# A change to a kernel

A Trainium2 kernel in raw Bass. Each change is traced through the code before it is run; then its result is given, and at the end why.

## The inputs

From the reference program:

~~~python
D_MODEL = 1024
BATCH = 1
SEQ = 512
DEPTH = 1
MEM_LEN = 256
FOX_HEADS = 8
FOX_HEAD_DIM = 64
DSA_HEADS = 8
DSA_HEAD_DIM = 64
IDX_HEADS = 8
IDX_DIM = 64
MEM_HEADS = 4
MEM_HEAD_DIM = 128
BRANCH_WIDTH = 512
N_BRANCHES = 3
D_FF = 2816
ROPE_THETA = 10000.0
Q_BLOCK = 128
TOPK_MAX = 256
EPS = 1e-6
SPLIT_SIZES = (
    BRANCH_WIDTH, BRANCH_WIDTH, BRANCH_WIDTH,
    FOX_HEADS,
    BRANCH_WIDTH, DSA_HEAD_DIM, DSA_HEAD_DIM,
    IDX_HEADS * IDX_DIM, IDX_DIM, IDX_HEADS,
    BRANCH_WIDTH,
    N_BRANCHES * D_MODEL,
)
SPLIT_POINTS = tuple(int(v) for v in np.cumsum(SPLIT_SIZES)[:-1])
D_IN = int(sum(SPLIT_SIZES))
HEAD_DIM = 64
N_HEADS_A = 8
N_KV_A = 2
N_HEADS_B = 8
N_KV_B = 2
WIDTH_A = N_HEADS_A * HEAD_DIM
WIDTH_B = N_HEADS_B * HEAD_DIM
MIX_WIDTH = WIDTH_A + WIDTH_B
WINDOW = 128
GRID_W = 64
D_FF_2 = ((8 * D_MODEL + 3 * 256 - 1) // (3 * 256)) * 256
IN_COLS = (N_HEADS_A + 2 * N_KV_A + N_HEADS_B + 2 * N_KV_B) * HEAD_DIM
def setup_inputs(seed=0):
    out = dict(first_inputs(seed))
    for name, value in second_inputs(seed + 1).items():
        if name != "x":
            out[name + "_2"] = value
    return out
def setup_inputs(seed=0):
    import zlib
    import numpy as np
    out = dict(_drawn_inputs(seed))
    spreads = {}
    factors = {'ffn1_norm': 3.6,
     'mix_norm': 3.261,
     'mem_norm': 8.0,
     'fox_q_norm': 8.0,
     'fox_k_norm': 8.0,
     'dsa_q_norm': 8.0,
     'dsa_k_norm': 8.0,
     'mem_q_norm': 8.0,
     'mem_k_norm': 8.0,
     'ffn2_norm': 5.041,
     'sink_b_2': 64.0,
     'norm_mix_pre_2': 7.77,
     'q_norm_a_2': 8.0,
     'k_norm_a_2': 8.0,
     'group_norm_a_2': 8.0,
     'group_norm_b_2': 8.0,
     'norm_mix_post_2': 8.0,
     'norm_ffn_pre_2': 8.0,
     'norm_ffn_post_2': 8.0}
    for name, (base, spread) in spreads.items():
        noise = np.random.default_rng([zlib.crc32(name.encode()), seed]).standard_normal(out[name].shape)
        drawn = base * np.exp(spread * noise) if base else spread * noise
        out[name] = __import__('jax').numpy.asarray(drawn.astype(out[name].dtype))
    for name, factor in factors.items():
        out[name] = (out[name] * factor).astype(out[name].dtype)
    return out
~~~

## The kernel

This version passes the check below. Parts that the changes do not touch are left out, as marked.

~~~python
from contextlib import ExitStack
import concourse.bass as bass
from concourse import mybir
ALU = mybir.AluOpType
ACT = mybir.ActivationFunctionType
AX = mybir.AxisListType
F32 = mybir.dt.float32
F32R = mybir.dt.float32r
I32 = mybir.dt.int32
P = 128
D = 1024
S = 512
MEM = 256
FF = 2816
HD = 64
KC = D // P
FT = FF // P
TT = S // P
# ... lines 19 to 33 left out
(G_F1, G_MIX, G_MEM, G_F2, G_PRE2, G_GN, G_POST2, G_FPRE2, G_FPOST2) = range(0, 72, 8)
G_FQ, G_FK, G_DQ, G_DK, G_MQ, G_MK, G_QA, G_KA, G_BF = range(72, 81)
N_GAIN = 82
C_ID, C_ONE, C_BLK, C_ROT, C_CAUSAL, C_UP, C_LOW, C_FREQ, C_SIGN = (
# ... lines 38 to 41 left out
U_PREP = U_DN1 + FT
# ... lines 43 to 45 left out
U_BR = U_GATE + 24
# ... lines 47 to 50 left out
U_WO2 = U_B2 + 12
U_GU3 = U_WO2 + 8
U_DN3 = U_GU3 + 2 * FT
N_UNITS = U_DN3 + FT
RAW = 4
SPL = 2
def two_blocks(nc, t, out):
    ctx = ExitStack()
    with ctx:
        def sem(name):
            return ctx.enter_context(nc.semaphore(name))
        top = [(nc.sbuf_base + 63) // 64 * 64]
        def at(name, shape, addr, dt=F32):
            return nc.alloc_sbuf_tensor_at(name, shape, dt, offset=addr)
# ... lines 65 to 74 left out
        w_hi = place("w_hi", [P, SPL, D], F32R)
        w_lo = place("w_lo", [P, SPL, D], F32R)
        hT = place("hT", [P, KC, S])
# ... lines 78 to 80 left out
        gain = place("gain", [P, N_GAIN + 2])
# ... lines 82 to 94 left out
        W = [work[:, i, :] for i in range(10)]
# ... lines 96 to 98 left out
        ones = const[:, C_ONE:C_ONE + P]
# ... lines 100 to 102 left out
        u_at = base
        u_hi = at("u_hi", [P, KC, S], u_at, F32R)
        u_lo = at("u_lo", [P, KC, S], u_at + 16384, F32R)
# ... lines 106 to 109 left out
        a_at = o_at
# ... lines 111 to 141 left out
        MASKED_K = tiles("k0h", "k0l", "k1h", "k1l")
# ... lines 143 to 170 left out
        o2T = at("o2T", [P, KC, S], a_at)
        tab2 = at("tab2", [P, 4, S], a_at + 16384)
        b2a = a_at + 24576
        ast, b2a = lay("a_", b2a, MASKED_K + values_of(TT, 3 * HD))
        bst, b2a = lay("b_", b2a, MASKED_K + values_of(TT, 3 * HD))
        p2, e_at = lay("p2_", u_at, (("ph", [P, TT * S]), ("pl", [P, TT * S])))
        assert e_at <= o_at
        ast |= p2
        bst |= p2
        ast["off"] = bst["off"] = SPREAD
        qa2, qb2 = [], []
        for i in range(4):
            for name, q in (("a", qa2), ("b", qb2)):
                q.append((at(f"q2{name}h{i}", [P, S], b2a, F32R), at(f"q2{name}l{i}", [P, S], b2a + 2048, F32R)))
                b2a += 4096
        raw_a = at("raw_a", [P, 3, S], b2a)
# ... lines 187 to 192 stand in the diff
        c_dram = nc.dram_tensor("forget_sums", (2, HEADS, S), F32, kind="Internal").ap()
# ... lines 194 to 200 stand in the diff
        ld_const, ld_gain, ld_x, ld_pos, ld_mem, ld_tab, ld_sink, ld_c = (
            sem(n) for n in ("ld_const", "ld_gain", "ld_x", "ld_pos", "ld_mem", "ld_tab", "ld_sink",
                             "ld_c"))
        stored = [sem("stored0"), sem("stored1")]
        gain_zero, gain_t, gain_ready, const_r, xt_done, x_ready, trig, trig_a = (
            sem(n) for n in ("gain_zero", "gain_t", "gain_ready", "const_r", "xt_done", "x_ready", "trig",
                             "trig_a"))
        n_sq, n_acc, n_std, n_rec, n_t, n_hi, n_lo = (
            sem("n_" + n) for n in ("sq", "acc", "std", "rec", "t", "hi", "lo"))
        f_gate, f_up, f_silu, f_prod, f_hi, f_lo, f_tile, f_out = (
            sem("f_" + n) for n in ("gate", "up", "silu", "prod", "hi", "lo", "tile", "out"))
        h_sq, h_raw, h_sum, h_std, h_rec, h_out = (
            sem("h_" + n) for n in ("sq", "raw", "sum", "std", "rec", "out"))
        r_raw, r_rot, r_cos, r_sin, r_out = (sem("r_" + n) for n in ("raw", "rot", "cos", "sin", "out"))
        s_hi, s_lo = sem("s_hi"), sem("s_lo")
        v_raw, v_t = sem("v_raw"), sem("v_t")
        a_s, a_max, a_neg, a_shift, a_t, a_e, a_pl, a_pv, a_o, a_den, a_rec, a_out = (
            sem("a_" + n) for n in ("s", "max", "neg", "shift", "t", "e", "pl", "pv", "o", "den", "rec", "out"))
        iw_t, iw_ready, fg, fg_a, c_ready, c_one = (
            sem(n) for n in ("iw_t", "iw_ready", "fg", "fg_a", "c_ready", "c_one"))
        ix_s, ix_relu, ix_acc, tk_max, tk_rep, tk_mask = (
            sem(n) for n in ("ix_s", "ix_relu", "ix_acc", "tk_max", "tk_rep", "tk_mask"))
        g_sig, o_split_hi, o_split, b_mul, b_add, b_hi, b_lo, res = (
            sem(n) for n in ("g_sig", "o_split_hi", "o_split", "b_mul", "b_add", "b_hi", "b_lo", "res"))
        mt_done, m_ready, ot_done, o_ready_a, o_ready_b = (
            sem(n) for n in ("mt_done", "m_ready", "ot_done", "o_ready_a", "o_ready_b"))
# ... lines 227 to 234 left out
        def _(sp):
# ... lines 236 to 255 left out
            def ffn(u0, gate, up, down):
# ... lines 257 to 266 left out
                def rows(j, k):
                    slot = (d0 + k) % RAW
# ... lines 269 to 277 left out
            slot = U_PREP % RAW
# ... lines 279 to 291 left out
            for mp in range(4):
                for place, n in enumerate(BRANCH_ORDER):
                    k = 3 * mp + place
                    slot = (U_BR + k) % RAW
                    unit(U_BR + k, slot, raw_as(slot, 4), cols(t["w_branch"][0, n], mp * 2 * P, 2 * P))
            def w_out(u0, w):
                with sp.Fori(0, 2) as i:
                    for k in range(4):
                        panel(u0 + 4 * i + k, (u0 + k) % RAW, w, (4 * i + k) * P)
# ... lines 301 to 303 left out
            for p in range(12):
                slot = (U_B2 + p) % RAW
                j, ab = p // 2 - 1, p % 2
                if j < 0 or j == 4:
                    panel(U_B2 + p, slot, w2, (KA, KB, VA, VB)[p % 2 + 2 * (j == 4)])
                else:
                    a = (QA, QB)[ab] + j * HD
                    halves(U_B2 + p, slot, w2, (0, a), (HD, a + 4 * HD), HD)
            for m in range(KC):
                slot = (U_WO2 + m) % RAW
                sp.wait_ge(split_ready, U_WO2 + m - RAW + 1)
                for ab in range(2):
                    for e in range(2):
                        rows = t["w_out_2"][0][512 * ab + 256 * e:512 * ab + 256 * (e + 1), m * P:(m + 1) * P]
                        sp.dma_start(raw_as(slot, KC)[HALVES[e], 4 * ab:4 * ab + 4, :],
                                     rows.rearrange("(j r) n -> r j n", r=HD)).then_inc(raw_loaded[slot], 16)
            ffn(U_GU3, t["w_gate_2"][0], t["w_up_2"][0], t["w_down_2"][0])
            for i in range(TT):
                sp.wait_ge(o_ready_a, i + 1)
                sp.wait_ge(o_ready_b, i + 1)
                sp.dma_start(out[0, i * P:(i + 1) * P, :], out_tok[:, i % 2, :]).then_inc(stored[i % 2], 16)
# ... lines 325 to 331 stand in the diff
        RR_PREP, RR_MEM, RR_FOX, RR_B2 = 0, 2, 6, 10
        S_MEM, S_FOX, S_IDX, S_DSA, S_B2 = 0, 12, 24, 29, 35
        VR_PREP, VR_MEM, VR_FOX, VR_B2 = 0, 1, 5, 9
# ... lines 335 to 341 stand in the diff
            return 0, qt + 1
        def window(qt):
            return max(0, qt - 1), min(TT, qt + 2)
        def whole(qt):
            return 0, TT
# ... lines 347 to 358 left out
        def steps_of(heads):
            steps = []
            n = 0
            for h, job in enumerate(heads):
                nk = job["keys"](TT - 1)[1]
                for kb in range(nk):
                    steps.append((h, kb, kb, len(steps), n))
                    n += 1
                if job["sink"] is not None:
                    steps.append((h, nk, None, len(steps), n))
            return steps
        def last_step(steps, h):
            return max(x[3] for x in steps if x[0] == h and x[2] is not None)
# ... lines 372 to 407 left out
        KEY_A, KEY_B = 1, 0
        V_A, V_B, LAST_B, LAST_A = 8, 11, 9, 10
        b2_heads = []
        for j in range(4):
            for job in pair(ast, whole, q=qa2[j]):
# ... lines 413 to 418 stand in the diff
        PV_LAG = 2
        @block.gpsimd
        def _(pool):
            loaded_value, used_value = pool.alloc_register("loaded_value"), pool.alloc_register("used_value")
            def value(reg, v):
# ... lines 424 to 427 left out
            def split(u, k, count):
                first = isinstance(u, int) and u < SPL
                loaded = value(loaded_value, count)
                used = value(used_value, u - SPL + 1)
                pool.wait_ge(raw_loaded[k], 16)
                pool.wait_ge(raw_loaded[k], loaded)
                if not first:
                    pool.wait_ge(unit_done, used)
                s = k % SPL
                pool.tensor_scalar(w_hi[:, s, :], raw[:, k, :], 1.0, 1.0, ALU.mult, ALU.mult).then_inc(hi_done, 1)
                pool.wait_ge(hi_done, u + 1)
                pool.tensor_tensor(w_lo[:, s, :], raw[:, k, :], w_hi[:, s, :].bitcast(F32),
                                   ALU.subtract).then_inc(split_ready, 1)
# ... lines 441 to 448 left out
            def run(a, b):
                while a < b and a % RAW:
                    one(a)
                    a += 1
                if a < b - RAW:
                    n = (b - a) // RAW
                    with pool.Fori(0, n) as i:
                        for k in range(RAW):
                            split(RAW * i + (a + k), k, 16 * i + landed(a + k))
                    a += RAW * n
                for u in range(a, b):
                    one(u)
            def b2_low_parts():
                t0, b0 = A_B2[1], A_B2[2]
                for h, i, kb, t, b in steps_of(b2_heads):
                    if kb is None:
                        continue
                    job = b2_heads[h]
# ... lines 467 to 470 left out
                    pool.tensor_tensor(job["st"]["pl"][:, at_p], prob[b % 3][:, c],
                                       job["st"]["ph"][:, at_p].bitcast(F32), ALU.subtract).then_inc(a_pl, 1)
            for u in range(RAW):
                one(u)
            run(RAW, U_PREP)
            for u in range(U_PREP, U_MEM):
                one(u)
            run(U_MEM, U_B2)
# ... lines 479 to 487 stand in the diff
                slot = per[0] if per else 0
                pe.wait_ge(split_ready, u + 1)
                for c in range(KC):
                    if before:
                        before(c)
                    wh = w_hi[:, slot, c * P:(c + 1) * P]
                    wl = w_lo[:, slot, c * P:(c + 1) * P]
                    pe.matmul(outs[:, 0:n], wh, rhs_hi[:, c, :], start=(c == 0), stop=False)
                    pe.matmul(outs[:, 0:n], wh, rhs_lo[:, c, :], start=False, stop=False)
                    last = pe.matmul(outs[:, 0:n], wl, rhs_hi[:, c, :], start=False, stop=(c == KC - 1))
                last.then_inc(unit_done, 1)
            def panel(u, slot, b, rhs, before=None):
                unit_mm(u, bank[b], rhs[0], rhs[1], per=(slot,), before=before)
            def amid(c0, *steps):
                def before(c):
                    if c == c0:
                        for step in steps:
                            step()
                return before
            U = (u_hi, u_lo)
            def sum_chunk(ni, c, b, n=S, per=KC):
                pe.wait_ge(n_sq, ni * KC + c + 1)
                pe.matmul(bank[b][:, 0:n], ones, W[c % 2][:, 0:n], start=(c % per == 0),
# ... lines 511 to 517 stand in the diff
                    sum_chunk(ni, c, c // per, n, per)
            def norm_wait(ni):
                def before(c):
                    pe.wait_ge(n_lo, SPLITS[ni] * KC + c + 1)
                return before
            def ffn(fi, u0, ni):
                def two(it, first):
                    for k in range(2):
# ... lines 526 to 530 left out
                        if first:
                            hook = amid(7 if ni == N_F1 else 1, lambda: sum_total(ni, SUM_BANK)) if k else norm_wait(ni)
# ... lines 533 to 540 left out
                def down(j, slot, start, stop):
                    pe.wait_ge(split_ready, d0 + j + 1)
                    pe.wait_ge(f_lo, fi * FT + j + 1)
                    for m in (4, 5, 6, 7, 0, 1, 2, 3):
                        if start and m == 0:
                            pe.wait_ge(f_up, fi * FT + FT)
                        wh = w_hi[:, slot, m * P:(m + 1) * P]
                        wl = w_lo[:, slot, m * P:(m + 1) * P]
# ... lines 549 to 551 left out
                    last.then_inc(unit_done, 1)
# ... lines 553 to 557 left out
                pe.wait_ge(split_ready, d0 + FT - 1)
# ... lines 559 to 561 left out
                for m, k in order:
# ... lines 563 to 566 left out
                    wh = w_hi[:, k, m * P:(m + 1) * P]
                    wl = w_lo[:, k, m * P:(m + 1) * P]
# ... lines 569 to 585 left out
            def attend(done, heads, part="all", hooks={}):
# ... lines 587 to 809 left out
            def branches(it, first):
                for kk in range(6):
                    k = 6 * it + kk
                    n = BRANCH_ORDER[kk % 3]
                    slot = kk % SPL
# ... lines 815 to 831 left out
            def w_out(u0, rhs, r0, before=None, later=None):
                for i in range(2):
                    for k in range(4):
                        if i:
                            pe.wait_ge(res, r0 + k + 1)
                        m = 4 * i + k
                        panel(u0 + m, k % SPL, k, rhs, before if m == 0 else later(m) if later else None)
# ... lines 839 to 842 left out
            def mixer_in():
# ... lines 844 to 853 left out
                def turn_a(j):
                    pe.wait_ge(h_out, H_B2 + j + 1)
                    if j:
                        pe.wait_ge(r_out, R_B2 + 2 * j)
                    rotate(7, raw_a[:, j % 3, :])
                def first_key(c):
                    if c == 0:
                        pe.wait_ge(f_out, KC + 3)
                    norm_wait(N_PRE)(c)
# ... lines 863 to 868 left out
                pe.wait_ge(n_std, N_PRE + 1)
                panel(u + 3, 1, 5, U, amid(1, lambda: sum_a(0)))
                def hooks(p):
# ... lines 872 to 877 left out
                    else:
                        at_c = {6: lambda: turn_a(j)}
                    if p == 11:
                        at_c[5] = lambda: (pe.wait_ge(r_out, R_B2 + 9), attend(A_B2, b2_heads, part="first"))
                        at_c[7] = lambda: (pe.wait_ge(h_std, H_B2 + 5), values(VR_B2, 6, W[0]))
                    return lambda c: at_c[c]() if c in at_c else None
                for p in range(4, 12):
                    j = (p - 4) // 2
                    if p % 2 == 0:
                        pe.wait_ge(qa_raw, j + 1)
                    else:
                        pe.wait_ge(r_raw, RR_B2 + j + 1)
                    panel(u + p, p % SPL, 2 + p % 4, U, hooks(p))
                attend(A_B2, b2_heads, part="rest", hooks={
# ... lines 892 to 901 stand in the diff
            pe.wait_ge(n_std, N_FPOST + 2)
            pe.wait_ge(x_ready, 3 * KC)
            for i in range(TT):
                if i >= 2:
                    pe.wait_ge(o_ready_a, i - 1)
                    pe.wait_ge(o_ready_b, i - 1)
                for half in range(2):
                    for c in range(4):
                        last = pe.transpose(bank[2 * (i % 2) + half][:, c * P:(c + 1) * P],
                                            hT[:, 4 * half + c, i * P:(i + 1) * P], ident)
                    last.then_inc(ot_done, 1)
        @block.scalar
        def _(act):
            def copy(out_, in_, s, **kw):
                act.activation(out_, in_, ACT.Copy, **kw).then_inc(s, 1)
            def load_root():
                act.activation(root_one[:, 0:1], ones[:, 0:1], ACT.Sqrt)
            def squares(ni, src, ready, n=S):
                for c in range(KC):
                    ready(c)
                    if ni * KC + c >= 2:
                        act.wait_ge(n_acc, ni * KC + c - 1)
                    act.activation(W[c % 2][:, 0:n], src[:, c, :], ACT.Square).then_inc(n_sq, 1)
                load_root()
            def norm_std(ni, n=S, groups=1, b=0):
                act.wait_ge(n_acc, ni * KC + KC)
                for g in range(groups):
                    act.activation(W[2 + g][:, 0:n], bank[b + g][:, 0:n], ACT.Sqrt, scale=groups / D, bias=EPS).then_inc(n_std, 1)
            def norm_hi(ni, dst, n=S):
# ... lines 931 to 941 stand in the diff
                    if eager:
                        square(c)
                if not eager:
                    for c in range(KC):
                        square(c)
                load_root()
                norm_std(ni, b=b)
# ... lines 949 to 965 left out
            def head_square(i, u, b, sq, rw, n=S):
                act.wait_ge(unit_done, u + 1)
                act.activation(sq[:, 0:n], bank[b][:, 0:n], ACT.Square).then_inc(h_sq, 1)
                copy(rw[:, 0:n], bank[b][:, 0:n], h_raw)
            def head_std(i, b, sq, width, n=S):
                act.wait_ge(h_sum, i + 1)
                act.activation(sq[:, 0:n], bank[b][:, 0:n], ACT.Sqrt, scale=1.0 / width, bias=EPS).then_inc(h_std, 1)
            def raw_copy(u, b, dst):
                act.wait_ge(unit_done, u + 1)
                copy(dst, bank[b][:], r_raw)
            def value_copy(u, b, dst, n=S):
                act.wait_ge(unit_done, u + 1)
                copy(dst[:, 0:n], bank[b][:, 0:n], v_raw)
            def attend(done, heads, put, hooks={}):
                s0, t0, b0, h0, g0 = done
                steps = steps_of(heads)
                def exps(h, i, kb, t, b):
                    job = heads[h]
                    o = bank[T_BANKS[t % 3]]
                    act.wait_ge(a_t, t0 + t + 1)
                    if kb is None:
                        r, k = job["rows"], job["sink"]
                        act.activation(sink_e[r], o[r, :], ACT.Exp, bias=sink[r, k:k + 1]).then_inc(a_e, 1)
                        return
                    nk = job["keys"](TT - 1)[1]
                    q0, q1 = q_blocks(job["keys"], kb)
                    c = slice(q0 * P, q1 * P)
                    if b >= nk:
                        act.wait_ge(a_pv, b0 + b - nk + 1)
                    n, at_p = (q1 - q0) * P, job["st"]["off"][kb]
                    act.activation(job["st"]["ph"][:, at_p:at_p + n], o[:, 0:n], ACT.Exp)
                    if b >= 3:
                        act.wait_ge(a_pl, b0 + b - 2)
                    act.activation(prob[b % 3][:, c], o[:, 0:(q1 - q0) * P], ACT.Exp).then_inc(a_e, 1)
                def output(h):
                    job = heads[h]
                    r, o = job["rows"], bank[O_BANKS[h % 2]]
                    act.wait_ge(a_pv, b0 + last_block(steps, h))
                    size = group(heads)
                    if h % size == 0 and not (isinstance(g0, int) and g0 + h == 0):
                        act.wait_ge(a_rec, g0 + h // size)
                    act.activation(put(r, h // size), o[r, :], ACT.Copy)
                    act.activation(den[r], bank[DEN_BANK][:] if job["den"] is None else o[job["den"], :],
                                   ACT.Copy).then_inc(a_o, 1)
                ends = {last_step(steps, h): h for h in range(len(heads))}
                for x in range(len(steps) + PV_LAG + 1):
                    if x in hooks:
                        hooks[x]()
                    if x < len(steps):
                        exps(*steps[x])
                    if x - PV_LAG - 1 in ends:
                        output(ends[x - PV_LAG - 1])
# ... lines 1018 to 1021 left out
            def value_high(vt, b, st):
                act.wait_ge(v_t, vt + 1)
                for e in range(2):
                    last = act.activation(st["vh"][:, :, 2 * e * HD:(2 * e + 1) * HD],
                                          bank[b][:].rearrange("p (k n) -> p k n", k=TT)[:, :, e * HD:(e + 1) * HD],
                                          ACT.Copy)
                last.then_inc(s_hi, 1)
# ... lines 1029 to 1180 left out
            gained_hi(N_F2, G_F2, lambda c: act.wait_ge(res, c + 1))
# ... lines 1182 to 1184 left out
            def mixer_in():
                def square_a(j):
                    act.wait_ge(qa_raw, j + 1)
                    if j >= 2:
                        act.wait_ge(h_out, H_B2 + j - 1)
                    act.activation(W[7 + 2 * (j % 2)], raw_a[:, j % 3, :], ACT.Square).then_inc(h_sq, 1)
                def std_a(j):
                    head_std(H_B2 + j, 6, W[7 + 2 * (j % 2)], HD)
                def copy_b(j):
                    if j >= 2:
                        act.wait_ge(s_lo, S_B2 + 2 * (j - 2) + 1)
                    raw_copy(U_B2 + 2 * j + 1, (3, 5)[j % 2], raw_b[:, j % 2, :])
                def high_a(j):
                    act.wait_ge(r_out, R_B2 + 2 * j + 2)
                    if j == 0:
                        halves_high((ast["k0h"], ast["k1h"]), raw_a[:, 0, :], s_hi)
                    else:
                        copy(qa2[j - 1][0][:], raw_a[:, j % 3, :], s_hi)
                def high_b(j):
                    act.wait_ge(r_out, R_B2 + 2 * j + 1)
                    if j == 0:
                        halves_high((bst["k0h"], bst["k1h"]), raw_b[:, 0, :], s_hi)
                    else:
                        copy(qb2[j - 1][0][:], raw_b[:, j % 2, :], s_hi, scale=HD ** -0.5)
# ... lines 1209 to 1213 left out
                for j in range(1, 5):
                    high_b(j - 1)
                    high_a(j - 1)
                    std_a(j)
                    if j < 4:
                        square_a(j + 1)
# ... lines 1220 to 1233 stand in the diff
            norm_std(N_FPOST)
            for i in range(TT):
                act.wait_ge(ot_done, 2 * i + 2)
                if i >= 2:
# ... lines 1238 to 1240 left out
        def _(dve):
            def norm_recip(std_no, n=S, groups=1):
                for g in range(groups):
                    dve.wait_ge(n_std, std_no + g + 1)
                    dve.reciprocal(W[2 + g][:, 0:n], W[2 + g][:, 0:n]).then_inc(n_rec, 1)
            def norm_split(ni, std_no, src, g0, hi, lo, n=S, groups=1):
                norm_recip(std_no, n, groups)
                per = KC // groups
                def low(c):
                    dve.wait_ge(n_hi, SPLITS[ni] * KC + c + 1)
                    dve.tensor_tensor(lo[:, c, :], W[4 + c % 2][:, 0:n], hi[:, c, :].bitcast(F32),
                                      ALU.subtract).then_inc(n_lo, 1)
                dve.wait_ge(n_rec, std_no + groups)
                for c in range(KC):
                    if c >= 2:
                        dve.wait_ge(n_lo, SPLITS[ni] * KC + c - 1)
                    dve.scalar_tensor_tensor(out=W[4 + c % 2][:, 0:n], in0=src[:, c, :], scalar=gain[:, g0 + c:g0 + c + 1],
                                             in1=W[2 + c // per][:, 0:n], op0=ALU.mult, op1=ALU.mult).then_inc(n_t, 1)
                    if c:
                        low(c - 1)
                low(KC - 1)
            def gained_low(ni, g0, c):
                dve.wait_ge(n_hi, SPLITS[ni] * KC + c + 1)
                dve.scalar_tensor_tensor(out=u_lo[:, c, :], in0=hT[:, c, :], scalar=gain[:, g0 + c:g0 + c + 1],
                                         in1=u_hi[:, c, :].bitcast(F32), op0=ALU.mult, op1=ALU.subtract).then_inc(n_lo, 1)
            def add_square(ni, c):
                if c == 0:
                    return
# ... lines 1269 to 1275 stand in the diff
                def two(it, first):
                    for k in range(2):
                        f = 2 * it + k
                        u = u0 + 4 * it + 2 * k
                        if not first:
                            dve.wait_ge(f_lo, fi * FT + f - 1)
                        dve.wait_ge(unit_done, u + 1)
                        dve.tensor_tensor(W[k], bank[2 * k][:], W[2], ALU.mult).then_inc(f_gate, 1)
                        dve.wait_ge(unit_done, u + 2)
                        dve.tensor_tensor(W[4 + k], bank[2 * k + 1][:], W[2], ALU.mult).then_inc(f_up, 1)
                        dve.wait_ge(f_up, fi * FT + f + 1)
                        dve.wait_ge(f_silu, fi * FT + f + 1)
                        dve.tensor_tensor(W[8 + k], W[6 + k], W[4 + k], ALU.mult).then_inc(f_prod, 1)
                        dve.wait_ge(f_hi, fi * FT + f + 1)
                        dve.tensor_tensor(hid_lo[:, f, :], W[8 + k], hid_hi[:, f, :].bitcast(F32),
                                          ALU.subtract).then_inc(f_lo, 1)
# ... lines 1292 to 1296 left out
                for m in range(KC):
                    if m < KC - 1:
                        dve.wait_ge(f_tile, fi * (KC - 1) + m + 1)
                    else:
                        dve.wait_ge(unit_done, u0 + 3 * FT)
                    finish(m)
            def half_residual(m):
                dve.scalar_tensor_tensor(out=hT[:, m, :], in0=bank[m][:], scalar=0.5, in1=hT[:, m, :],
                                         op0=ALU.mult, op1=ALU.add).then_inc(f_out, 1)
            def head_norm(i, sq, rw, g, n=S):
# ... lines 1307 to 1309 left out
                dve.scalar_tensor_tensor(out=rw[:, 0:n], in0=rw[:, 0:n], scalar=gain[:, g:g + 1], in1=sq[:, 0:n],
                                         op0=ALU.mult, op1=ALU.mult).then_inc(h_out, 1)
            def rope(j, src, b, cos, sin, tmp, dst_):
                if src is dst_:
                    dve.wait_ge(r_rot, j + 1)
                dve.tensor_tensor(dst_, src, cos, ALU.mult).then_inc(r_cos, 1)
# ... lines 1316 to 1318 left out
                dve.tensor_tensor(tmp, bank[b][:], sin, ALU.mult).then_inc(r_sin, 1)
# ... lines 1320 to 1325 left out
            def attend(done, heads, put, part="all", hooks={}, lows=True):
                s0, t0, b0, h0, g0 = done
# ... lines 1328 to 1357 left out
                def output(g):
# ... lines 1359 to 1370 left out
                    dve.tensor_tensor(o, o, inverse, ALU.mult).then_inc(a_out, 1)
# ... lines 1372 to 1393 left out
            def halves_low(i, dst_, src, hi):
                dve.wait_ge(s_hi, i + 1)
                for e in range(2):
                    last = dve.tensor_tensor(dst_[e][HALVES[e], :], src[HALVES[e], :], hi[e][HALVES[e], :].bitcast(F32),
                                             ALU.subtract)
# ... lines 1399 to 1404 left out
            def value_low(i, st, b):
                dve.wait_ge(s_hi, i + 1)
                for e in range(2):
                    c = slice(2 * e * HD, (2 * e + 1) * HD)
                    last = dve.tensor_tensor(st["vl"][:, :, c],
                                             bank[b][:].rearrange("p (k n) -> p k n", k=TT)[:, :, e * HD:(e + 1) * HD],
                                             st["vh"][:, :, c].bitcast(F32), ALU.subtract)
                last.then_inc(s_lo, 1)
# ... lines 1413 to 1419 stand in the diff
                    dve.wait_ge(n_t, SCALED[ni] * KC + c + 1)
                    dve.tensor_tensor(hT[:, c, :], hT[:, c, :], W[4 + c % 2], ALU.add).then_inc(x_ready, 1)
                for c in range(KC):
                    if c >= 2:
                        dve.wait_ge(x_ready, x0 + c - 1)
                    dve.scalar_tensor_tensor(out=W[4 + c % 2], in0=src[:, c, :], scalar=gain[:, g0 + c:g0 + c + 1],
# ... lines 1426 to 1437 stand in the diff
                dve.tensor_copy(hT[:, c, :], bank[c][:]).then_inc(x_ready, 1)
            dve.wait_ge(gain_t, 1)
            dve.tensor_copy(gain[:, 0:N_GAIN], bank[1][:, 0:N_GAIN]).then_inc(const_r, 1)
            dve.wait_ge(const_r, 1)
            for g, scale in ((G_FQ, HD ** -0.5), (G_DQ, HD ** -0.5), (G_QA, HD ** -0.5), (G_MQ, P ** -0.5)):
                last = dve.tensor_scalar(gain[:, g:g + 1], bank[1][:, g:g + 1], float(scale), None, ALU.mult)
            last.then_inc(gain_ready, 1)
            dve.wait_ge(gain_ready, 1)
            for c in range(KC):
                gained_low(N_F1, G_F1, c)
            for c in range(KC):
                add_square(N_F1, c)
# ... lines 1450 to 1454 left out
            def angles():
# ... lines 1456 to 1472 left out
                for dst_, turns, quarter in ((W[0], n, 0.0), (W[1], m, 1.5707963267948966)):
                    src = a
                    for part in TWO_PI:
                        link(dve.scalar_tensor_tensor(out=dst_, in0=turns, scalar=-part, in1=src,
                                                      op0=ALU.mult, op1=ALU.add))
                        src = dst_
# ... lines 1479 to 1641 left out
            def mixer_in():
# ... lines 1643 to 1650 left out
                def raw_v_of(e):
                    dve.wait_ge(unit_done, U_B2 + 10 + e + 1)
                    dve.tensor_tensor(W[e], bank[4 + e][:], r_all, ALU.mult).then_inc(v_raw, 1)
                def norm_a(j):
                    head_norm(H_B2 + j, W[7 + 2 * (j % 2)], raw_a[:, j % 3, :], G_KA if j == 0 else G_QA)
                def turn_a(j):
                    x = raw_a[:, j % 3, :]
                    rope(R_B2 + 2 * j + 1, x, 7, tab2[:, 0, :], tab2[:, 1, :], turn_tmp[:], x)
# ... lines 1659 to 1661 left out
                def low_a(j):
                    s = S_B2 + (LAST_A if j == 4 else 2 * j + 1)
                    if j == 0:
                        halves_low(s, (ast["k0l"], ast["k1l"]), raw_a[:, 0, :], (ast["k0h"], ast["k1h"]))
                    else:
                        low(s, qa2[j - 1][1][:], raw_a[:, j % 3, :], qa2[j - 1][0][:])
                def low_b(j):
                    s = S_B2 + (LAST_B if j == 4 else 2 * j)
                    x = raw_b[:, j % 2, :]
                    if j == 0:
                        halves_low(s, (bst["k0l"], bst["k1l"]), x, (bst["k0h"], bst["k1h"]))
                        return
                    hi, lo = qb2[j - 1]
                    dve.wait_ge(s_hi, s + 1)
                    dve.scalar_tensor_tensor(out=lo[:], in0=x, scalar=float(HD ** -0.5), in1=hi[:].bitcast(F32),
                                             op0=ALU.mult, op1=ALU.subtract).then_inc(s_lo, 1)
# ... lines 1678 to 1681 left out
                last.then_inc(tab_scaled, 1)
                raw_a_of(1)
                norm_a(0)
                dve.wait_ge(tab_scaled, 1)
                turn_b(0)
                dve.wait_ge(h_out, H_B2 + 1)
                turn_a(0)
                low_b(0)
                for j in range(1, 5):
# ... lines 1691 to 1693 left out
                    else:
                        raw_v_of(0)
                    turn_b(j)
                    low_a(j - 1)
                    dve.wait_ge(h_out, H_B2 + j + 1)
                    if j < 4:
# ... lines 1700 to 1716 stand in the diff
            norm_add(N_FPOST, N_FPOST + 1, fT, G_FPOST2, 2 * KC)
            for i in range(TT):
                dve.wait_ge(ot_done, 2 * i + 1)
                if i >= 2:
                    dve.wait_ge(stored[i % 2], 16 * (i // 2))
# ... lines 1722 to 1769 left out
~~~

## The check

Each version is built for the chip and then run in the instruction-level simulator with its race detector on. The run must end, and the outputs must be finite and agree with the reference within bounds. A version can fail by a data race, a semaphore race, a deadlock, NaN or inf, wrong values, a read of memory that it has not written, or a refusal by the build. The simulator fills memory that was never written with NaN and refuses most reads of bytes that still belong to an earlier tile. The race detector takes semaphore waits and drains, with what follows from them, as order. Queue order serves between TensorE's matmuls and transposes, except in the row-tile case below; on another engine it does not order a compute instruction's write after an earlier compute instruction's read, whatever the distance. It also counts as data races, when nothing orders them, two engines on one PSUM bank and 32-partition quadrant, reads included; two matmuls from different row tiles of one tiling mode into one bank and quadrant; and two Pool instructions in which different Q7 cores both read or both write the same 16 partitions, the cores being counted from each operand's start partition. A wait on an engine's compute instruction covers its earlier compute instructions. Most reads of SBUF or PSUM bytes last written under another tensor's name are refused, padding included.

## Change 1, to the kernel above

~~~diff
--- before.py
+++ after.py
@@ -187,6 +187,8 @@
         raw_b = at("raw_b", [P, 2, S], b2a + 3 * 2048)
         turn_tmp = at("turn_tmp", [P, S], b2a + 5 * 2048)
         assert b2a + 6 * 2048 <= nc.sbuf_usable_end
+        ou_hi = at("ou_hi", [P, KC, S], u_at + 16384, F32R)
+        ou_lo = at("ou_lo", [P, KC, S], a_at, F32R)
         fT = at("fT", [P, KC, S], u_at)
         mo = at("mo", [P, KC, S], a_at + 16384)
         out_tok = at("out_tok", [P, 2, D], a_at)
@@ -194,7 +196,7 @@
         bank = [ctx.enter_context(nc.psum_tensor(f"bank{i}", [P, S], F32)) for i in range(8)]
         raw_loaded = [sem(f"raw_loaded{i}") for i in range(RAW)]
         c_stored = sem("c_stored")
-        tab_scaled, qa_raw = sem("tab_scaled"), sem("qa_raw")
+        tab_scaled, qa_raw, g_part = sem("tab_scaled"), sem("qa_raw"), sem("g_part")
         hi_done = sem("hi_done")
         split_ready = sem("split_ready")
         unit_done = sem("unit_done")
@@ -325,7 +327,7 @@
             for s in stored:
                 sp.wait_ge(s, 16 * TT // 2)
         N_F1, N_MIX, N_MEM, N_F2, N_PRE, N_GRP, N_POST, N_FPRE, N_FPOST = range(9)
-        SCALED = {N_MIX: 0, N_MEM: 1, N_GRP: 2, N_POST: 3, N_FPOST: 4}
+        SCALED = {N_MIX: 0, N_MEM: 1, N_POST: 2, N_FPOST: 3}
         SPLITS = {N_F1: 0, N_MIX: 1, N_MEM: 2, N_F2: 3, N_PRE: 4, N_GRP: 5, N_FPRE: 6}
         H_PREP, H_MEM, H_FOX, H_DQ, H_B2 = 0, 1, 9, 17, 21
         R_PREP, R_IQ, R_DQ, R_B2 = 0, 2, 6, 10
@@ -335,7 +337,16 @@
         VT_MEM, VT_FOX, VT_DSA, VT_B2 = 0, 4, 8, 9
         A_MEM, A_FOX, A_DSA, A_B2 = (0, 0, 0, 0, 0), (16, 8, 8, 4, 4), (48, 40, 40, 12, 8), (80, 72, 72, 20, 12)
         def square_of(ni, c):
+            if ni == N_FPRE:
+                return mo[:, c, :]
+            if ni == N_GRP:
+                return (W[0], W[1], raw_a[:, 0, :], raw_a[:, 1, :], raw_a[:, 2, :], raw_b[:, 0, :], raw_b[:, 1, :],
+                        turn_tmp[:])[c]
             return W[(0, 1, 4, 5, 6, 7, 8, 9)[c] if ni == N_PRE else c % 2]
+        def total_of(ni):
+            return W[6 if ni == N_POST else 3]
+        def o2_chunk(g):
+            return (g % 2) * 4 + g // 2
         def done_before(base, per, i):
             return tuple(a + b * i for a, b in zip(base, per))
         def causal(qt):
@@ -413,6 +424,8 @@
                 b2_heads.append(job | {"q_ready": S_B2 + (LAST_A if j == 3 else 2 * j + 3) + 1, "v_ready": S_B2 + V_A + 1})
             for job in pair(bst, window, q=qb2[j], extra=lambda *a, j=j: band(qb2[j][0], *a), extra_t=band_t, sinks=j):
                 b2_heads.append(job | {"q_ready": S_B2 + (LAST_B if j == 3 else 2 * j + 2) + 1, "v_ready": S_B2 + V_B + 1})
+        b2_steps = steps_of(b2_heads)
+        b2_ends = [last_step(b2_steps, 2 * g + 1) for g in range(KC)]
         S_BANKS, T_BANKS, O_BANKS, DEN_BANK = (0, 1), (2, 3, 4), (6, 7), 5
         SUM_BANK = 4
         I_BANKS = 0, 1, 6
@@ -479,9 +492,12 @@
             for u in range(U_B2, U_WO2 + SPL):
                 one(u)
             b2_low_parts()
-            for u in range(U_WO2 + SPL, U_GU3):
+            for u in range(U_WO2 + SPL, U_GU3 + SPL):
                 one(u)
-            run(U_GU3, N_UNITS)
+            for c in range(KC):
+                pool.wait_ge(n_t, SCALED[N_POST] * KC + c + 1)
+                pool.tensor_tensor(hT[:, c, :], hT[:, c, :], W[4 + c % 2], ALU.add).then_inc(x_ready, 1)
+            run(U_GU3 + SPL, N_UNITS)
         @block.tensor
         def _(pe):
             def unit_mm(u, outs, rhs_hi, rhs_lo, n=S, per=None, before=None):
@@ -511,7 +527,7 @@
                           stop=(c % per == per - 1)).then_inc(n_acc, 1)
             def sum_total(ni, b):
                 pe.wait_ge(n_acc, ni * KC + KC - 1)
-                pe.matmul(bank[b][:], ones, W[3], start=True, stop=True).then_inc(n_acc, 1)
+                pe.matmul(bank[b][:], ones, total_of(ni), start=True, stop=True).then_inc(n_acc, 1)
             def norm_sum(ni, n=S, groups=1):
                 per = KC // groups
                 for c in range(KC):
@@ -892,10 +908,30 @@
                     3: lambda: (pe.wait_ge(r_out, R_B2 + 10), values(VR_B2 + 1, 5, W[1]))})
             mixer_in()
             pe.wait_ge(a_o, A_B2[3] + 16)
-            norm_sum(N_GRP, groups=2)
-            pe.wait_ge(n_std, N_GRP + 2)
-            w_out(U_WO2, U, 8, norm_wait(N_GRP), lambda m: amid(4, lambda: sum_chunk(N_POST, m - 1, SUM_BANK)))
-            sum_chunk(N_POST, KC - 1, SUM_BANK)
+            def group_sum(ab):
+                pe.wait_ge(n_acc, N_GRP * KC + KC - 2)
+                pe.matmul(bank[6 + ab][:], ones, W[ab], start=True, stop=True).then_inc(n_acc, 1)
+            def w_out_2():
+                for m in range(KC):
+                    slot, b = m % SPL, 2 * (m % 3)
+                    if m >= 3:
+                        pe.wait_ge(res, KC + m - 2)
+                    pe.wait_ge(split_ready, U_WO2 + m + 1)
+                    for c in (0, 4, 1, 5, 2, 6, 3, 7):
+                        if m == 0:
+                            pe.wait_ge(n_lo, SPLITS[N_GRP] * KC + 2 * (c % 4) + c // 4 + 1)
+                        if m == 1 and c == 1:
+                            group_sum(0)
+                            group_sum(1)
+                        o = bank[b + c // 4][:]
+                        wh = w_hi[:, slot, c * P:(c + 1) * P]
+                        wl = w_lo[:, slot, c * P:(c + 1) * P]
+                        pe.matmul(o, wh, ou_hi[:, c, :], start=c % 4 == 0, stop=False)
+                        pe.matmul(o, wh, ou_lo[:, c, :], start=False, stop=False)
+                        last = pe.matmul(o, wl, ou_hi[:, c, :], start=False, stop=c % 4 == 3)
+                    last.then_inc(unit_done, 1)
+                sum_total(N_POST, 6)
+            w_out_2()
             pe.wait_ge(n_std, N_POST + 2)
             ffn(2, U_GU3, N_FPRE)
             norm_sum(N_FPOST)
@@ -931,11 +967,13 @@
                 for c in range(KC):
                     act.wait_ge(n_t, SCALED[ni] * KC + c + 1)
                     act.activation(dst[:, c, :], W[4 + c % 2][:, 0:n], ACT.Copy).then_inc(n_hi, 1)
+            def square_in(ni, c, src):
+                if c >= 2 and ni not in (N_PRE, N_FPRE):
+                    act.wait_ge(n_acc, ni * KC + max(1, c - 2))
+                act.activation(square_of(ni, c), src[:, c, :], ACT.Square).then_inc(n_sq, 1)
             def gained_hi(ni, g0, ready, b=SUM_BANK, eager=True):
                 def square(c):
-                    if c >= 2 and ni != N_PRE:
-                        act.wait_ge(n_acc, ni * KC + max(1, c - 2))
-                    act.activation(square_of(ni, c), hT[:, c, :], ACT.Square).then_inc(n_sq, 1)
+                    square_in(ni, c, hT)
                 for c in range(KC):
                     ready(c)
                     act.activation(u_hi[:, c, :], hT[:, c, :], ACT.Identity, scale=gain[:, g0 + c:g0 + c + 1]).then_inc(n_hi, 1)
@@ -1220,14 +1258,23 @@
                         copy_b(j + 1)
                 value_high(VT_B2, 6, ast)
                 act.wait_ge(ld_sink, 16)
-                attend(A_B2, b2_heads, lambda r, g: o2T[r, (g % 2) * 4 + g // 2, :], hooks={
-                    2: lambda: high_b(4), 3: lambda: high_a(4), 5: lambda: value_high(VT_B2 + 1, 5, bst)})
+                def group_high(g):
+                    c = o2_chunk(g)
+                    act.wait_ge(a_out, A_B2[4] + g + 1)
+                    act.activation(ou_hi[:, c, :], o2T[:, c, :], ACT.Identity,
+                                   scale=gain[:, G_GN + c:G_GN + c + 1]).then_inc(n_hi, 1)
+                    act.activation(square_of(N_GRP, g), o2T[:, c, :], ACT.Square).then_inc(n_sq, 1)
+                hooks = {b2_ends[g] + PV_LAG + 4: lambda g=g: group_high(g) for g in range(KC - 1)}
+                hooks |= {2: lambda: high_b(4), 3: lambda: high_a(4), 5: lambda: value_high(VT_B2 + 1, 5, bst)}
+                attend(A_B2, b2_heads, lambda r, g: o2T[r, o2_chunk(g), :], hooks=hooks)
+                group_high(KC - 1)
+                load_root()
+                norm_std(N_GRP, groups=2, b=6)
             mixer_in()
-            squares(N_GRP, o2T, lambda c: act.wait_ge(a_out, A_B2[4] + 8))
-            norm_std(N_GRP, groups=2)
-            norm_hi(N_GRP, u_hi)
-            squares(N_POST, mo, lambda c: act.wait_ge(res, KC + c + 1))
-            norm_std(N_POST, b=SUM_BANK)
+            for m in range(KC):
+                act.wait_ge(res, KC + m + 1)
+                square_in(N_POST, m, mo)
+            norm_std(N_POST, b=6)
             gained_hi(N_FPRE, G_FPRE2, lambda c: act.wait_ge(x_ready, KC + c + 1))
             ffn(2)
             squares(N_FPOST, fT, f_here(2))
@@ -1269,7 +1316,8 @@
                 dve.wait_ge(n_sq, ni * KC + c + 1)
                 if c > 1:
                     dve.wait_ge(n_acc, ni * KC + c - 1)
-                dve.tensor_tensor(W[3], square_of(ni, 0) if c == 1 else W[3], square_of(ni, c), ALU.add).then_inc(n_acc, 1)
+                total = total_of(ni)
+                dve.tensor_tensor(total, square_of(ni, 0) if c == 1 else total, square_of(ni, c), ALU.add).then_inc(n_acc, 1)
             def ffn(fi, u0, ni, std_no, finish, between=None):
                 norm_recip(std_no)
                 dve.wait_ge(n_rec, std_no + 1)
@@ -1413,7 +1461,7 @@
             def value_ones(st):
                 dve.memset(st["vh"][:, :, HD:2 * HD].bitcast(F32), 1.0)
                 dve.memset(st["vl"][:, :, HD:2 * HD].bitcast(F32), 0.0)
-            def norm_add(ni, std_no, src, g0, x0, also=None):
+            def norm_add(ni, std_no, src, g0, x0):
                 norm_recip(std_no)
                 dve.wait_ge(n_rec, std_no + 1)
                 def add(c):
@@ -1426,12 +1474,7 @@
                                              in1=W[2], op0=ALU.mult, op1=ALU.mult).then_inc(n_t, 1)
                     if c:
                         add(c - 1)
-                    if c >= 2 and also:
-                        also(c - 2)
                 add(KC - 1)
-                if also:
-                    also(KC - 2)
-                    also(KC - 1)
             dve.memset(gain_rows[:], 0.0).then_inc(gain_zero, 1)
             for c in range(KC):
                 dve.wait_ge(xt_done, c + 1)
@@ -1700,17 +1743,53 @@
                         turn_a(j)
                         low_b(j)
                 def put(r, g):
-                    return o2T[r, (g % 2) * 4 + g // 2, :]
+                    return o2T[r, o2_chunk(g), :]
+                def group_low(g):
+                    c = o2_chunk(g)
+                    dve.wait_ge(n_hi, SPLITS[N_GRP] * KC + g + 1)
+                    dve.wait_ge(n_sq, N_GRP * KC + g + 1)
+                    dve.scalar_tensor_tensor(out=ou_lo[:, c, :], in0=o2T[:, c, :], scalar=gain[:, G_GN + c:G_GN + c + 1],
+                                             in1=ou_hi[:, c, :].bitcast(F32), op0=ALU.mult, op1=ALU.subtract).then_inc(n_lo, 1)
+                    if g >= 2:
+                        if g >= 4:
+                            dve.wait_ge(n_acc, N_GRP * KC + g - 3)
+                        dve.tensor_tensor(W[g % 2], W[g % 2], square_of(N_GRP, g), ALU.add).then_inc(n_acc, 1)
                 attend(A_B2, b2_heads, put, part="first")
-                attend(A_B2, b2_heads, put, part="rest", lows=False, hooks={
-                    0: lambda: value_low(S_B2 + V_A, ast, 6), 1: lambda: raw_v_of(1), 2: lambda: turn_a(4),
-                    3: lambda: (low_b(4), low_a(4)), 5: lambda: value_low(S_B2 + V_B, bst, 5)})
+                hooks = {b2_ends[g] + PV_LAG + 6: lambda g=g: group_low(g) for g in range(KC - 1)}
+                hooks |= {0: lambda: value_low(S_B2 + V_A, ast, 6), 1: lambda: raw_v_of(1), 2: lambda: turn_a(4),
+                          3: lambda: (low_b(4), low_a(4)), 5: lambda: value_low(S_B2 + V_B, bst, 5)}
+                attend(A_B2, b2_heads, put, part="rest", lows=False, hooks=hooks)
+                group_low(KC - 1)
             mixer_in()
-            norm_split(N_GRP, N_GRP, o2T, G_GN, u_hi, u_lo, groups=2)
+            def join(m):
+                b = 2 * (m % 3)
+                dve.wait_ge(unit_done, U_WO2 + m + 1)
+                dve.tensor_tensor(mo[:, m, :], bank[b][:], W[2], ALU.mult).then_inc(g_part, 1)
+                if m >= 2:
+                    dve.wait_ge(res, KC + m - 1)
+                dve.tensor_tensor(W[4 + m % 2], bank[b + 1][:], W[3], ALU.mult).then_inc(g_part, 1)
+                dve.wait_ge(g_part, 2 * m + 2)
+                dve.tensor_tensor(mo[:, m, :], mo[:, m, :], W[4 + m % 2], ALU.add).then_inc(res, 1)
+            norm_recip(N_GRP, groups=2)
+            dve.wait_ge(n_rec, N_GRP + 2)
             for m in range(KC):
-                dve.wait_ge(unit_done, U_WO2 + m + 1)
-                dve.tensor_copy(mo[:, m, :], bank[m % 4][:]).then_inc(res, 1)
-            norm_add(N_POST, N_POST + 1, mo, G_POST2, KC, lambda c: (gained_low(N_FPRE, G_FPRE2, c), add_square(N_FPRE, c)))
+                join(m)
+                if m:
+                    add_square(N_POST, m - 1)
+            add_square(N_POST, KC - 1)
+            norm_recip(N_POST + 1)
+            dve.wait_ge(n_rec, N_POST + 2)
+            for c in range(KC):
+                if c >= 2:
+                    dve.wait_ge(x_ready, KC + c - 1)
+                dve.scalar_tensor_tensor(out=W[4 + c % 2], in0=mo[:, c, :], scalar=gain[:, G_POST2 + c:G_POST2 + c + 1],
+                                         in1=W[2], op0=ALU.mult, op1=ALU.mult).then_inc(n_t, 1)
+                if c >= 2:
+                    gained_low(N_FPRE, G_FPRE2, c - 2)
+            gained_low(N_FPRE, G_FPRE2, KC - 2)
+            gained_low(N_FPRE, G_FPRE2, KC - 1)
+            for c in range(KC):
+                add_square(N_FPRE, c)
             def to_fT(m):
                 dve.tensor_copy(fT[:, m, :], bank[m][:]).then_inc(f_out, 1)
             ffn(2, U_GU3, N_FPRE, N_FPRE + 1, to_fT)
~~~

### Trace

1. Hunks in order.
- Tensors: `ou_hi` at `u_at + 16384`, `ou_lo` at `a_at`.
- Semaphore `g_part`; `SCALED` renumbered.
- `square_of` gets N_FPRE (`mo`) and N_GRP (W[0], W[1], raw_a, raw_b, turn_tmp); new `total_of`, `o2_chunk`, `b2_ends`.
- Pool: two more `one` units, then eight adds into hT with `x_ready`.
- PE: `w_out_2` with bank pairs 0/1, 2/3, 4/5; `group_sum` in banks 6, 7; N_POST total in bank 6.
- ACT: `group_high` hooks, N_GRP std from banks 6/7, N_POST squares.
- DVE: `group_low`, `join`, scaling for POST, FPRE lows and adds; `also` leaves `norm_add`.

2. Layout. p2 holds two [P, 2048] tiles, 8192 bytes each at four bytes an element, so it ends at u_at+16384, where `ou_hi` begins. ou_hi covers u_lo. Could ACT overwrite u_lo while projections read it? `group_high(0)` waits `a_out` for group 0; that follows ACT's `output`, which waits `a_pv` from the PE. The PE issued panel 11 before `part="rest"`, and matmuls complete in order. The write is therefore late enough.

3. `ou_lo[:, c, :]` has the bytes of `o2T[:, c, :]`. Is the in-place DVE op safe? Both sides walk the same addresses, and two tensor inputs rule out a 2-port mode. ACT's two reads of o2T are closed by `dve.wait_ge(n_hi, ...+g+1)` and `dve.wait_ge(n_sq, ...+g+1)`. PE later reads it as ou_lo, the name last written.

4. Hook indices. An a pair takes 8 steps, a b pair 10 with sinks. Last key steps are 7, 16, 25, 34, 43, 52, 61, 70. ACT hooks: 13, 22, ..., 67; its loop goes to 74. DVE hooks: 15, ..., 69. None collides with 0 to 5. Can ACT at x=13 wait for an a_out that DVE cannot reach? ACT's `output(1)` ran at x=10 and exps 0 to 12 are issued. DVE's output position is in left-out lines; with 13 exps finished and three T banks, there is slack of a couple of steps. No cycle is printed.

5. Square slots. g=0 and g=1 use W[0], W[1]: PE's `values(..., W[0])` and `values(..., W[1])` precede, in PE order, the PV work behind a_out. g=3 uses raw_a slot 1, last used by j=4. ACT read it itself in `high_a(4)`, so queue order would not be enough; but DVE's `low_a(4)` waits s_hi and precedes a_out, closing that. raw_b slot 0 at g=5 is alike; turn_tmp's last reader is DVE, earlier than a_out.

6. Group sums. g=2: W[0] += square 2, n_acc 41. g=3: W[1], 42. g=4 waits 40+1, which is g=2's add. g=7 waits 44, g=5's add, and makes 46. PE waits 5*8+6 = 46, adds 47 and 48; `norm_std(N_GRP)` waits 48. Even g gives chunks 0-3 (g//2), odd g gives 4-7: groups match `scale=2/D`.

7. w_out_2, m=0. Order 0, 4, 1, 5 waits n_lo 41, 42, 43, 44; chunk 4 is g=1, so right. Banks 0/1 start at c=0 and c=4 with `start`, two different banks, so no bits are cleared across groups. `a_o`+16 closes ACT's reads of banks 5 to 7, and the attention chain closes S and T banks. m=3 reuses 0/1 and waits res 9, join(0). m=7 uses 2/3 and waits res 13, join(4), which had 2/3. group_sum at m=1 needs no join, so ACT std, then recip, then join(0) can go; PE can reach m=2 without res. No deadlock.

8. join. m=0: mo from bank 0, W[4] from bank 1, g_part 2 waited, add, res 9. m=2 waits res 9 before W[4]; m=7 waits res 14, join(5), the last W[5] user. mo overlays tab2 and the ast keys; unit_done follows the attention, so these are dead. One PSUM input each.

9. N_POST squares. ACT's square 0 overwrites W[0] after n_acc 48, so after group_sum read it. Square 2 waits n_acc 49, made by add_square(1), which read W[0] and W[1]. DVE issues add_square(1) after join(2), and that needs no square 2. Square 7 waits 53, the add of square 5. Totals are in W[6], not W[3], which joins still read. DVE makes 55; `sum_total(N_POST, 6)` waits 55 and makes 56. Bank 6 was read by ACT before its squares, hence earlier.

10. n_std: five, then 6, 7 for GRP and 8 for POST. `norm_recip(N_POST + 1)` waits 8, and PE's `N_POST + 2` is 8. n_rec matches. n_t lacks GRP's eight, and SCALED puts POST at 16, FPOST at 24: consistent. The `norm_hi` lookup is no longer made for N_GRP.

11. Pool adds. c=0 waits n_t 17, writes hT, x_ready 9. DVE c=2 waits x_ready 8+1 = 9, so W[4] was read; c=7 waits 14, the add of c=5. Two SBUF inputs are legal on Pool. Does Pool's earlier `one(U_GU3+1)` block? It needs unit_done U_GU3, all w_out_2 units, none of which needs the adds. PE's ffn finds its first two units split; the rest follow the adds. `one` is partly hidden but already serves arbitrary units.

12. FPRE. ACT waits x_ready 8+c+1, writes u_hi, squares into mo[c]; Pool's add followed n_t c, so DVE's scale had read mo[c]. DVE's `gained_low(c-2)` waits n_hi, behind that x_ready, and only needs n_t already issued: for c=2 ACT needs add 0. u_lo over ou_hi: DVE is past n_rec 8, which follows all w_out matmuls. Adds into W[3] come after the joins through the same chain. Later ffn writes of W[4], W[5] are behind n_hi for c=7, so behind Pool's reads.

13. Arithmetic: the group reciprocal is applied after the contraction, per token, while gain is per partition before it. That equals normalising first; hi plus lo retains the split precision.

14. Weighing: no printed fault. The riskiest access is ACT's square into raw_a and W slots during attention, closed by `act.wait_ge(a_out, A_B2[4] + g + 1)`. What stays open is the unseen DVE output position against the hooks. The forecast is a pass.

Verdict before the run: it passes the check (chance of passing: 82 in 100).

### Result

The version passed the check. It also gave the right result on a Trainium2 chip.

## Why change 1 passed

A near version failed with a semaphore race:

~~~text
SemaphoreRace: PE (I-6490) waits for semaphore $130 n_acc >= 46, which can be met by DVE (I-10950) (incremented it to 46) and also by PE (I-6479) (incremented it to 47): on hardware the wait may pass after either.
~~~

From that version to this one:

~~~diff
--- before.py
+++ after.py
@@ -910,5 +910,5 @@
             pe.wait_ge(a_o, A_B2[3] + 16)
             def group_sum(ab):
-                pe.wait_ge(n_acc, N_GRP * KC + 5 + ab)
+                pe.wait_ge(n_acc, N_GRP * KC + KC - 2)
                 pe.matmul(bank[6 + ab][:], ones, W[ab], start=True, stop=True).then_inc(n_acc, 1)
             def w_out_2():
@@ -921,6 +921,7 @@
                         if m == 0:
                             pe.wait_ge(n_lo, SPLITS[N_GRP] * KC + 2 * (c % 4) + c // 4 + 1)
-                        if m == 1 and c in (1, 6):
-                            group_sum(0 if c == 1 else 1)
+                        if m == 1 and c == 1:
+                            group_sum(0)
+                            group_sum(1)
                         o = bank[b + c // 4][:]
                         wh = w_hi[:, slot, c * P:(c + 1) * P]
~~~

The tightest place is `n_acc`, which both DVE and PE increment during the group norm. DVE's adds for g=2 to g=7 take it from 40 to 46, and the two `group_sum` matmuls add 47 and 48. In this version both matmuls wait for `N_GRP * KC + KC - 2`, which is 46. PE increments only after DVE's last add, so only DVE can bring the count to 46. The second matmul's wait is already met by the first one's.

The near version waited for `N_GRP * KC + 5 + ab`. `group_sum(0)` passed at 45, the add for g=6, which completes the even total in W[0]. Its own increment could then land before or after DVE's add for g=7. If it lands first, it supplies 46, and `group_sum(1)` may read W[1] before the odd total is finished. The message names exactly this: `n_acc >= 46` met by DVE at 46 or by PE, which made 47 in that run.

The change of `c in (1, 6)` to `c == 1` only moves the second matmul. The wait value is what removes the race. The rule comes from the check and the message: an increment that a wait does not count must be ordered after the wait or after the increments that the wait counts.

The trace in hindsight. The forecast was right. Step 6 decided it: DVE reaches 46, PE waits for 46, then adds 47 and 48. It did not spell out that a wait at 45 would let PE's increment stand in for DVE's last add, but its counts exclude that. Step 4 left open DVE's output position against the hooks, and step 11 rested on the partly hidden `one`. The passing run settles both doubts as to deadlock in the simulator, and the correct chip run agrees.

To carry over. When two engines increment one semaphore in a shared phase, check for each wait on it that every increment the wait does not count is ordered after the wait or after the increments that the wait counts. Completeness of the operand that the incrementing engine reads is not enough, because an early increment can meet a later wait.
